# A change to a kernel

A Trainium2 kernel in raw Bass. Each change is traced through the code before it is run; then its result is given, and at the end why.

## The inputs

From the reference program:

~~~python
D_MODEL = 2048
BATCH = 1
SEQ = 256
DEPTH = 1
HEAD_DIM = 128
N_HEADS_DIL = 8
N_HEADS_FOX = 8
D_DIL = N_HEADS_DIL * HEAD_DIM
D_FOX = N_HEADS_FOX * HEAD_DIM
DIL_PATTERNS = ((128, 1), (512, 4), (2048, 16))
MAX_WINDOW = 2048
Q_BLOCK = 128
ROPE_THETA = 500000.0
ROPE_DIM = HEAD_DIM // 4
D_FF = 5632
NORM_EPS = 1e-6
IN_SPLITS = (D_DIL, D_DIL, D_DIL, D_FOX, D_FOX, D_FOX, N_HEADS_FOX, D_MODEL, D_MODEL)
IN_COLS = sum(IN_SPLITS)
kernel_name = "hybrid_dilated_fox_gated_macaron"
_drawn_inputs = setup_inputs
def setup_inputs(seed: int = 0) -> dict:
    key = jax.random.key(seed)
    ks = jax.random.split(key, 20)
    f32 = jnp.float32
    def w(k, shape, fan_in):
        return jax.random.normal(k, shape, f32) * fan_in ** -0.5
    def gain(k):
        return 1.0 + 0.02 * jax.random.normal(k, (DEPTH, D_MODEL), f32)
    return {
        "x": jax.random.normal(ks[0], (BATCH, SEQ, D_MODEL), f32),
        "ffn1_norm": gain(ks[1]),
        "ffn1_w_gate": w(ks[2], (DEPTH, D_MODEL, D_FF), D_MODEL),
        "ffn1_w_up": w(ks[3], (DEPTH, D_MODEL, D_FF), D_MODEL),
        "ffn1_w_down": w(ks[4], (DEPTH, D_FF, D_MODEL), D_FF),
        "mix_norm": gain(ks[5]),
        "w_in": w(ks[6], (DEPTH, D_MODEL, IN_COLS), D_MODEL),
        "b_forget": 4.0 + jax.random.normal(ks[7], (DEPTH, N_HEADS_FOX), f32),
        "b_gate_dil": 0.02 * jax.random.normal(ks[8], (DEPTH, D_MODEL), f32),
        "b_gate_fox": 0.02 * jax.random.normal(ks[9], (DEPTH, D_MODEL), f32),
        "w_proj_dil": w(ks[10], (DEPTH, D_DIL, D_MODEL), D_DIL),
        "w_proj_fox": w(ks[11], (DEPTH, D_FOX, D_MODEL), D_FOX),
        "w_out": w(ks[12], (DEPTH, D_MODEL, D_MODEL), D_MODEL),
        "ffn2_norm": gain(ks[13]),
        "ffn2_w_gate": w(ks[14], (DEPTH, D_MODEL, D_FF), D_MODEL),
        "ffn2_w_up": w(ks[15], (DEPTH, D_MODEL, D_FF), D_MODEL),
        "ffn2_w_down": w(ks[16], (DEPTH, D_FF, D_MODEL), D_FF),
        "final_norm": 1.0 + 0.02 * jax.random.normal(ks[17], (D_MODEL,), f32),
    }
def setup_inputs(seed=0):
    import zlib
    import numpy as np
    out = dict(_drawn_inputs(seed))
    spreads = {}
    factors = {'ffn1_norm': 6.193,
     'mix_norm': 8.0,
     'b_gate_dil': 49.476,
     'b_gate_fox': 47.422,
     'ffn2_norm': 7.144,
     'final_norm': 7.996}
    for name, (base, spread) in spreads.items():
        noise = np.random.default_rng([zlib.crc32(name.encode()), seed]).standard_normal(out[name].shape)
        drawn = base * np.exp(spread * noise) if base else spread * noise
        out[name] = __import__('jax').numpy.asarray(drawn.astype(out[name].dtype))
    for name, factor in factors.items():
        out[name] = (out[name] * factor).astype(out[name].dtype)
    return out
~~~

## The kernel

This version passes the check below. Parts that the changes do not touch are left out, as marked.

~~~python
import numpy as np
import concourse.bass as bass
from concourse import mybir
F32 = mybir.dt.float32
F32R = mybir.dt.float32r
BF16 = mybir.dt.bfloat16
ALU = mybir.AluOpType
ACT = mybir.ActivationFunctionType
AXIS_X = mybir.AxisListType.X
P = 128
SEQ = 256
TT = SEQ // P
D_MODEL = 2048
D_FF = 5632
HEADS = 8
D_MIX = HEADS * P
ROPE_DIM = P // 4
# ... lines 18 to 23 left out
CH = 512
KT = D_MODEL // P
CT = CH // P
NN = D_MODEL // CH
# ... lines 28 to 30 left out
LOADS = 4
FFN_RING, MIX_RING = 6, 4
WIDE, HALF_W, DOWN = 8, 4, 8
FIRST, STEP = 2 * WIDE, 33
FIRST_LOADS, STEP_LOADS = FIRST // 2, 12
STEPS = FF_CHUNKS - 1
FFN_SLABS = FIRST + STEPS * STEP + DOWN
# ... lines 38 to 44 stand in the diff
M_DIRECT_AT, M_DIRECT_GROUP, M_DIRECT_LOADS = (7, 16), 3, (2, 5)
M_PROJ_AT, M_PROJ_LOADS, M_DOWN_AT, MERGE_STEP, MERGE_LOADS = 25, 8, 33, 41, 16
M_FREE = (-6, -4, -2, 0, 5, 7, 9, 14, 16, 18, 23, 25, 27, 29, 31, 33)
M_PAIRS, M_SUMS, M_COMBINED = 3, 12, 5
M_THIRD, M_SPLIT_COUNT = 2, (1, 3, 2)
M_TOKENS_AT = M_PROJ_AT + 3
MERGES = NN - 1
# ... lines 52 to 58 stand in the diff
PAIR_AT, PAIR_GROUPS, PAIR_SLABS = (0, 7, 18), (1, 2, 3), 7
PAIRS = len(PAIR_AT)
DIRECT_AT, DIRECT_GROUP = 14, 0
DOWN_AT = STEP - DOWN
T3, T1, T2, T4 = 0, 1, 2, 3
S1, S2, S3, S4 = 0, 1, 2, 3
PRODUCTS = (("sum", T3), ("gate", 0), ("sum", T1), ("sum", T2), ("up", 1), ("sum", T4), ("gate", 1))
SUM_PLACE = {T3: 0, T2: 0, T1: 1, T4: 1}
SUMS_STEP = 4 * PAIRS
SUMS = SUMS_STEP * STEPS
PAIR_LOADS, DIRECT_LOADS, DOWN_LOADS = ((0, 1), (2, 3), (6, 7)), (4, 5), 8
FREE = (-6, -4, -2, 0, 5, 7, 12, 14, 16, 18, 23, 25)
def step_slab(r):
    for pair, first in enumerate(PAIR_AT):
# ... lines 73 to 78 left out
    for pair, first in enumerate(M_PAIR_AT):
        if first <= r < first + PAIR_SLABS:
            return "paired", pair, r - first
    for d, first in enumerate(M_DIRECT_AT):
# ... lines 83 to 86 left out
F_ROWS = P
C_ID, C_CUM, C_DIL, C_COS, C_SIN, C_TRI, C_END = 0, 128, 384, 768, 832, 896, 1024
def constants():
# ... lines 90 to 99 left out
    for t in range(TT):
        ang = (t * P + p).astype(np.float32)[:, None] * inv_freq[None, :].astype(np.float32)
        at = t * ROPE_DIM
        c[:, C_COS + at:C_COS + at + ROPE_DIM] = np.tile(np.cos(ang), 2)
# ... lines 104 to 106 left out
class Place:
    def __init__(self, start, load, per=0, loads=0, i=None):
        assert load % LOADS == 0 and loads % LOADS == 0
        self.start, self.load, self.per, self.loads, self.i = start, load, per, loads, i
        if start < MIX:
            self.origin, self.ring = 0, FFN_RING
        elif start < FFN2:
            self.origin, self.ring = MIX, MIX_RING
        else:
            self.origin, self.ring = FFN2_ORIGIN, FFN_RING
    def slab(self, offset):
        n = self.start + offset
        return n if self.i is None else self.i * self.per + n
    def slot(self, offset):
        assert self.per % self.ring == 0
        return (self.start + offset - self.origin) % self.ring
    def landed(self, l):
# ... lines 124 to 132 stand in the diff
def first_place(f):
    return Place(FFN_START[f], FFN_LOAD[f])
def step_place(f, s, stride=0, i=None):
    return Place(FFN_START[f] + FIRST + s * STEP, FFN_LOAD[f] + FIRST_LOADS + s * STEP_LOADS,
                 stride * STEP, stride * STEP_LOADS, i)
def last_place(f):
    return Place(FFN_START[f] + LAST, FFN_LOAD[f] + FIRST_LOADS + STEPS * STEP_LOADS)
def build(nc, x, ffn1_norm, ffn1_w_gate, ffn1_w_up, ffn1_w_down, mix_norm, w_in, b_forget,
# ... lines 141 to 148 left out
    in_w, out_w = rows(w_in), rows(w_out)
# ... lines 150 to 152 left out
    def sb(name, shape, dt=F32):
# ... lines 154 to 161 left out
    raw = sb("raw", [P, LOADS, CT, CH])
# ... lines 163 to 166 left out
    hT_lo = sb("hT_lo", [P, CT, SEQ], F32R)
    merge_pairs = nc.alloc_sbuf_tensor_at("merge_pairs", [P, 2, 4, 2, P], F32, offset=hT_at)
    qT_at = nc.sbuf_base
    qT = sb("qT", [P, 2 * HEADS, SEQ])
    kT_at = nc.sbuf_base
    kT = sb("kT", [P, 2 * HEADS, SEQ])
    assert kT_at - qT_at == nc.sbuf_base - kT_at == 2 * HEADS * SEQ * 4
# ... lines 174 to 184 stand in the diff
    merge_lo = nc.alloc_sbuf_tensor_at("merge_lo", [P, 2, 4, 2, P], F32R, offset=v_at + 16 * P * 4)
    merge_at = nc.sbuf_base
    chunk_buf = sb("chunk_buf", [P, TT, CH])
    merge_sum_0 = nc.alloc_sbuf_tensor_at("merge_sum_0", [P, 2, CH], F32, offset=merge_at)
    merge_third = nc.alloc_sbuf_tensor_at("merge_third", [P, 4, 2, P], F32, offset=merge_at)
# ... lines 190 to 193 left out
    gate_buf = sb("gate_buf", [P, 2, TT, CH])
# ... lines 195 to 200 left out
    pair_sums = nc.alloc_sbuf_tensor_at("pair_sums", [P, 4, 2, P], F32, offset=bias_at)
    probs_at = nc.sbuf_base
    partial = sb("partial", [P, 3, CH])
# ... lines 204 to 207 left out
    tab = sb("tab", [P, C_END])
# ... lines 209 to 212 left out
    rope_a = sb("rope_a", [P, TT, CT, ROPE_DIM])
    rope_b_at = nc.sbuf_base
    rope_b = sb("rope_b", [P, TT, CT, ROPE_DIM])
# ... lines 216 to 243 left out
    rstd = sb("rstd", [P, TT])
    rstd_q = sb("rstd_q", [P, TT])
# ... lines 246 to 249 left out
    ps = nc.alloc_psum_tensor("ps", [P, 8, CH], F32)
    A, B, C, T = 0, 2, 4, 6
    SCORES, PROBS_T, QK_T, HEAD_OUT = 4, 5, 6, 7
    M1, M6, M7, M5, GATE, UP1, UP0 = 0, 1, 2, 3, 4, 6, 7
# ... lines 254 to 259 stand in the diff
    def slot_lo(place, offset):
        s = place.slot(offset)
        return w_lo[:, s] if s < MIX_RING else more_lo[:, s - MIX_RING]
    def raw_half(place, offset):
        return raw[:, offset // 2 % LOADS, offset % 2 * 2:offset % 2 * 2 + 2, :]
    def step_source(r):
        kind, pair, o = step_slab(r)
        if kind == "paired":
            what, which = PRODUCTS[o]
            if what == "sum":
                return sums[:, SUM_PLACE[which]], None
            l = PAIR_LOADS[pair][what == "gate"]
# ... lines 272 to 277 stand in the diff
    def merge_source(r):
        kind, which, o = merge_slab(r)
        if kind == "paired":
            what, part = PRODUCTS[o]
            if what == "sum":
                return merge_sums[SUM_PLACE[part]], None
            l = M_PAIR_LOADS[which][what == "gate"]
# ... lines 285 to 287 left out
    ident = tab[:, C_ID:C_ID + P]
    cum = tab[:, C_CUM:C_CUM + 2 * P]
    dil_bias = tab[:, C_DIL:C_DIL + 3 * P]
    def sem(name):
        return nc.alloc_semaphore(name)
    raw_landed = [sem(f"raw_landed{n}") for n in range(LOADS)]
# ... lines 294 to 297 left out
    first_gains_landed = sem("first_gains_landed")
    gains_landed = sem("gains_landed")
    forget_landed = sem("forget_landed")
# ... lines 301 to 306 stand in the diff
    merge_s_lo = sem("merge_s_lo")
    merge_summed = sem("merge_summed")
    merge_m1_copied = sem("merge_m1_copied")
# ... lines 310 to 318 left out
    hi_ready = sem("hi_ready")
    lo_ready = sem("lo_ready")
    slab_done = sem("slab_done")
# ... lines 322 to 331 left out
    rstd_ready = sem("rstd_ready")
# ... lines 333 to 339 left out
    evac = sem("evac")
    rotated = sem("rotated")
    turned = sem("turned")
    qk_raw = sem("qk_raw")
    qk_out = sem("qk_out")
# ... lines 345 to 347 left out
    ft_copied = sem("ft_copied")
# ... lines 349 to 382 left out
    out_ready = [[sem(f"out_ready{t}_{n}") for n in range(NN)] for t in range(TT)]
# ... lines 384 to 386 left out
    COMBINED = 5
    GAINED = {(t, n): TT * n + t + 1 if n < 2 else TT * (1 + t) + n + 1 for n in range(NN) for t in range(TT)}
    HID = {0: 0, "mix": FF_CHUNKS * TT, 1: (FF_CHUNKS + NN) * TT}
# ... lines 390 to 395 stand in the diff
    block = nc.Block()
    with block:
        @block.sync
        def _(sp):
            sp.dma_start(gain_rows[:, :], ffn1_norm.rearrange("l (k p) -> (l k) p", p=P))\
# ... lines 401 to 404 left out
            def load(place, offset, src):
                l = offset // 2
                if place.load + l >= LOADS:
                    sp.wait_ge(lo_ready, place.slab(offset - 2 * LOADS + 2))
                sp.dma_start(raw[:, l % LOADS], src).then_inc(raw_landed[l % LOADS], 16)
            def load_wide(place, offset, w, cols, k_tiles=KT):
                for kk in range(k_tiles // CT):
                    load(place, offset + 2 * kk, w[:, CT * kk:CT * (kk + 1), cols])
# ... lines 413 to 415 left out
            def load_step(place, l, src):
                sp.wait_ge(lo_ready, place.slab(FREE[l]))
                sp.dma_start(raw[:, l % LOADS], src).then_inc(raw_landed[l % LOADS], 16)
            def ffn(f):
                first = first_place(f)
                if f == 0:
                    load_x(0)
                    sp.dma_start(raw[:, 0, 0:2], gate_w[0][:, 0:2, 0:CH]).then_inc(first_half_landed, 16)
                    load_x(1)
                    sp.dma_start(raw[:, 0, 2:4], gate_w[0][:, 2:4, 0:CH]).then_inc(raw_landed[0], 16)
# ... lines 426 to 433 left out
                with sp.Fori(0, STEPS) as i:
# ... lines 435 to 443 left out
                    load_group(PAIR_LOADS[2][0], PAIR_GROUPS[2], up_w)
                    load_group(PAIR_LOADS[2][1], PAIR_GROUPS[2], gate_w)
                    for n in range(NN):
# ... lines 447 to 456 stand in the diff
                    load_wide(place, part * WIDE, in_w, bass.ds(i * CH + (3 + part) * D_MIX, CH))
            def merge(place, n, cols, proj_cols, gd_cols, gf_cols):
                if n is not None:
                    sp.wait_ge(gate_pre, n * (2 * TT))
                for g, b in enumerate((b_gate_dil, b_gate_fox)):
                    sp.dma_start(gate_bias[:, g, :], b[:, cols].broadcast_to([P, CH]))\
# ... lines 463 to 469 left out
            for q in range(MERGES):
                place, n = merge_place(q), q + 1
                gates = (G_COL + D_MODEL + n * CH, G_COL + n * CH)
                sp.wait_ge(gate_pre, n * (2 * TT))
# ... lines 474 to 476 left out
                def load_merge(l, src):
                    sp.wait_ge(lo_ready, place.slab(M_FREE[l]))
                    sp.dma_start(raw[:, l % LOADS], src).then_inc(raw_landed[l % LOADS], 16)
# ... lines 480 to 508 left out
        def scaled(n, t):
            return hidden[:, t] if n % 2 == 0 else partial[:, t]
# ... lines 511 to 514 left out
        def tiles(ap):
            return ap.rearrange("p (k c) -> p k c", c=P)
        @block.tensor
        def _(pe):
            def pe_loop(n):
                return nc.Fori(0, n, engines=(mybir.EngineType.PE,), hint_back_edge=True)
            def slab(place, offset, banks, lhs, k0, first, last):
                hi_w, lo_w = slot_hi(place, offset), slot_lo(place, offset)
                pe.wait_ge(lo_ready, place.slab(offset + 1))
                for j in range(2):
                    for t in range(TT):
                        hi, lo = lhs(k0 + j, t)
                        acc = ps[:, banks[t], :]
                        nc.tensor.matmul(acc, hi, hi_w[:, j], start=first and j == 0, stop=False)
                        nc.tensor.matmul(acc, hi, lo_w[:, j], start=False, stop=False)
                        done = nc.tensor.matmul(acc, lo, hi_w[:, j], start=False,
                                                stop=last and j == 1)
                done.then_inc(slab_done, 1)
            def product(place, offset, bank, lhs, first, last):
                hi_w, lo_w = slot_hi(place, offset), slot_lo(place, offset)
                pe.wait_ge(lo_ready, place.slab(offset + 1))
                acc = ps[:, bank, :]
                for j in range(2):
                    hi, lo = lhs(j)
                    nc.tensor.matmul(acc, hi, hi_w[:, j], start=first and j == 0, stop=False)
                    nc.tensor.matmul(acc, hi, lo_w[:, j], start=False, stop=False)
                    done = nc.tensor.matmul(acc, lo, hi_w[:, j], start=False, stop=last and j == 1)
                done.then_inc(slab_done, 1)
            def of_x(k, t):
                return xT_hi[:, k, tokens(t)], xT_lo[:, k, tokens(t)]
# ... lines 545 to 548 left out
            def wide(place, offset, banks, o):
                slab(place, offset + o, (banks, banks + 1), of_x, 2 * o, o == 0, o == WIDE - 1)
# ... lines 551 to 627 left out
                def of_tile(odd, t):
                    return lambda j: of_x(CT * PAIR_GROUPS[pair] + 2 * j + odd, t)
# ... lines 630 to 634 left out
            def ffn(f, b):
# ... lines 636 to 676 left out
                first = first_place(f)
# ... lines 678 to 689 left out
            def direct_up(place, offset, k0, first, last):
                hi_w, lo_w = slot_hi(place, offset), slot_lo(place, offset)
                pe.wait_ge(lo_ready, place.slab(offset + 1))
                for j in range(2):
                    for t, bank in ((0, UP0), (1, UP1)):
                        hi, lo = of_x(k0 + j, t)
                        acc = ps[:, bank, :]
                        begin = first and j == 0 and t == 1
                        end = last and j == 1 and t == 1
                        nc.tensor.matmul(acc, hi, hi_w[:, j], start=begin, stop=False)
                        nc.tensor.matmul(acc, hi, lo_w[:, j], start=False, stop=False)
                        done = nc.tensor.matmul(acc, lo, hi_w[:, j], start=False, stop=end)
                done.then_inc(slab_done, 1)
            def transpose_qk(t, count, from_sem, from_count):
                pe.wait_ge(from_sem, from_count)
                if t > 0:
                    pe.wait_ge(qk_out, count)
                for k in range(CT):
# ... lines 708 to 713 stand in the diff
                    pe.wait_ge(f_z_ready, TT)
                    pe.wait_ge(qk_out, QK_TILES)
                    pe.wait_ge(tables_round, 3)
                if h == HEADS:
                    pe.wait_ge(qk_out, 2 * QK_TILES)
# ... lines 719 to 725 left out
                if h < HEADS:
                    mm(early, q[:, 0:P], k[:, 0:P], start=True, stop=True)
                    done = mm(late, q[:, P:2 * P], k, start=True, stop=True)
                else:
# ... lines 730 to 735 left out
                    done = mm(diag, ident_b[:, :], tri_b[:, :], start=False, stop=True)
                done.then_inc(scores, 1)
            def sum_forget():
                pe.wait_ge(f_neg_split, 1)
                pe.wait_ge(tables_round, 3)
                for t in range(TT):
                    for part in (f_neg_hi, f_neg_lo):
                        done = nc.tensor.matmul(ps[0:F_ROWS, HEAD_OUT, t * P:SEQ], part[:, t],
                                                cum_r[:, 0:SEQ - t * P], start=t == 0 and part is f_neg_hi,
                                                stop=t == 1 and part is f_neg_lo)
                done.then_inc(f_summed, 1)
# ... lines 747 to 779 left out
            nc.tensor.transpose(ps[:, C, 0:KT], gain_rows[:, :], ident[0:KT, 0:KT]).then_inc(gains_raw, 1)
# ... lines 781 to 788 left out
            def forget_chunk(n):
                acc = ps[0:2 * HEADS, B, 0:SEQ]
                pe.wait_ge(xt_lo, (NN + n + 1) * TT)
                for k in range(n * CT, (n + 1) * CT):
                    nc.tensor.matmul(acc, f_both[:, k], xT_hi[:, k], start=k == 0, stop=False)
                    done = nc.tensor.matmul(acc, f_both[:, k], xT_lo[:, k], start=False, stop=k == KT - 1)
                if n == NN - 1:
                    done.then_inc(ft_done, 1)
            pe.wait_ge(f_split_lo, 1)
# ... lines 798 to 826 stand in the diff
                                                ident[0:2 * HEADS, 0:2 * HEADS]).then_inc(f_done, 1)
                    if e == SUM_FORGET:
                        sum_forget()
                    if part > 0 and o in (2, 4):
                        t = o // 2 - 1
                        transpose_qk(t, QK_TILES + (half * 2 + part - 1) * TT + t, evac,
# ... lines 833 to 843 left out
            for g, banks in enumerate((A, B)):
                pe.wait_ge(evac, 2 * QKV_TILES - (1 - g) * TT)
# ... lines 846 to 866 left out
                def of_tile(p, odd, t):
                    return lambda j: of_x(CT * M_PAIR_GROUPS[p] + 2 * j + odd, t)
# ... lines 869 to 924 left out
        def _(act):
# ... lines 926 to 929 left out
            def round_slab(place, offset):
                if place.start == 0 and offset == 0:
                    act.wait_ge(first_half_landed, 16)
                elif offset % 2 == 0 or place.start == 0 and offset == 1:
                    act.wait_ge(raw_landed[offset // 2 % LOADS], place.landed(offset // 2))
                n = place.start + offset
                if place.origin <= n < place.origin + MIX_RING and n >= MIX:
                    act.wait_ge(slab_done, n - (5 if place.origin == MIX else MIX_RING - 1))
                elif n >= place.origin + place.ring:
                    act.wait_ge(slab_done, place.slab(offset - place.ring + 1))
                nc.scalar.activation(slot_hi(place, offset), raw_half(place, offset),
                                     ACT.Copy).then_inc(hi_ready, 1)
# ... lines 942 to 1089 left out
            def end_down(place):
# ... lines 1091 to 1099 left out
                for t in range(TT):
# ... lines 1101 to 1107 left out
                    for n in (1, 3):
                        act.wait_ge(gained, GAINED[t, n])
                        nc.scalar.activation(y_gain[:, t, chunk(n)], y_gain[:, t, chunk(n)], ACT.Copy,
                                             scale=rstd[:, t:t + 1]).then_inc(out_ready[t][n], 1)
# ... lines 1112 to 1126 left out
            def evacuate(place, offset, part, banks, v_cols):
                act.wait_ge(rstd_ready, 2)
                act.wait_ge(slab_done, place.slab(offset))
                for t in range(TT):
                    dst = chunk_buf[:, t] if part < 2 else v_sb[:, t, v_cols]
                    factor = (rstd_q if part == 0 else rstd)[:, t:t + 1]
                    nc.scalar.activation(dst, ps[:, banks + t], ACT.Copy, scale=factor)\
                      .then_inc(evac, 1)
            def copy_qk(part, heads, t, count):
# ... lines 1136 to 1151 stand in the diff
                    act.wait_ge(head_out, h + 1)
                    nc.scalar.activation(yT_hi[:, h], ps[:, HEAD_OUT, 0:SEQ], ACT.Copy).then_inc(y_hi, 1)
                if 1 <= s <= HEADS:
                    h = h0 + s - 1
                    act.wait_ge(pt_raw, h + 1)
                    nc.scalar.activation(probsT[:, :], ps[:, PROBS_T, 0:3 * P], ACT.Copy)\
                      .then_inc(pt_copied, 1)
                if s < HEADS:
                    h = h0 + s
                    act.wait_ge(rowmax, (h + 1) * TT)
                    for t, cols in enumerate((slice(0, P), slice(P, 3 * P))):
                        source = biased[:, cols] if h < HEADS else ps[:, SCORES, cols]
                        nc.scalar.activation(probs[:, cols], source, ACT.Exp,
                                             bias=neg_max[:, t:t + 1],
                                             accum_out=denom[:, t:t + 1]).then_inc(exped, 1)
            place = mix_place(FOX)
            for c in range(6):
                half, part = divmod(c, 3)
# ... lines 1170 to 1175 stand in the diff
                        act.wait_ge(f_exp, 1)
                        nc.scalar.activation(f_soft[:, :, :], f_soft[:, :, :], ACT.Ln, bias=1.0)\
                          .then_inc(f_soft_ready, 1)
                    if e == SUM_FORGET + 2:
                        act.wait_ge(f_summed, 1)
                        nc.scalar.activation(f_rows[:, :], ps[0:F_ROWS, HEAD_OUT, 0:SEQ],
                                             ACT.Copy).then_inc(f_rows_hi, 1)
# ... lines 1183 to 1196 left out
            def round_merge(q, offset):
# ... lines 1198 to 1203 left out
                src, l = merge_source(offset)
                if l is None:
                    kind, pair, o = merge_slab(offset)
                    act.wait_ge(merge_summed, q * M_SUMS + 4 * pair + PRODUCTS[o][1] + 1)
# ... lines 1208 to 1266 left out
        def _(dve):
            chain = [0]
            def link(done):
                chain[0] += 1
                done.then_inc(small, 1)
                dve.wait_ge(small, chain[0])
            def split_slab(place, offset):
                dve.wait_ge(hi_ready, place.slab(offset + 1))
                nc.vector.tensor_tensor(slot_lo(place, offset), raw_half(place, offset),
                                        slot_hi(place, offset).bitcast(F32), ALU.subtract).then_inc(lo_ready, 1)
# ... lines 1277 to 1497 left out
            def end_down(place):
# ... lines 1499 to 1507 left out
                for t in range(TT):
# ... lines 1509 to 1534 left out
                    for n in (0, 2):
                        dve.wait_ge(gained, GAINED[t, n])
                        nc.vector.tensor_scalar(y_gain[:, t, chunk(n)], y_gain[:, t, chunk(n)],
                                                rstd[:, t:t + 1], None, ALU.mult).then_inc(out_ready[t][n], 1)
            nc.vector.memset(inv_denom[:, :], 0.0).then_inc(added, 2)
            dve.wait_ge(gains_raw, 1)
            nc.vector.tensor_copy(gains[:, 0:KT], ps[:, C, 0:KT]).then_inc(gains_ready, 1)
# ... lines 1542 to 1552 left out
            nc.vector.tensor_copy(gains[:, KT:3 * KT], ps[:, C + 1, 0:2 * KT]).then_inc(gains_ready, 1)
# ... lines 1554 to 1556 left out
            for o in (4, 5):
                split_slab(first_place(0), o)
            for t in range(TT):
                split_x(0, 3, t)
            ffn(0, 0)
            take_mean(1)
# ... lines 1563 to 1589 stand in the diff
                    dve.wait_ge(y_hi, h + 1)
                    nc.vector.tensor_tensor(yT_lo[:, h], ps[:, HEAD_OUT, 0:SEQ], yT_hi[:, h].bitcast(F32),
                                            ALU.subtract).then_inc(y_lo, 1)
                if s < HEADS:
                    h = h0 + s
                    dve.wait_ge(scores, h + 1)
                    if h < HEADS:
                        nc.vector.tensor_tensor(biased[:, :], ps[:, SCORES, 0:3 * P], dil_bias,
                                                ALU.add).then_inc(score_biased, 1)
                        dve.wait_ge(score_biased, h + 1)
                    for t, cols in enumerate((slice(0, P), slice(P, 3 * P))):
                        source = biased[:, cols] if h < HEADS else ps[:, SCORES, cols]
                        nc.vector.tensor_reduce(neg_max[:, t:t + 1], source, AXIS_X,
                                                ALU.max, negate=True).then_inc(rowmax, 1)
            def normalise(h):
                dve.wait_ge(exped, (h + 1) * TT)
                link(nc.vector.reciprocal(inv_denom[:, :], denom[:, :]))
                for t, cols in enumerate((slice(0, P), slice(P, 3 * P))):
                    nc.vector.tensor_scalar(probs[:, cols], probs[:, cols], inv_denom[:, t:t + 1], None,
                                            ALU.mult).then_inc(normed, 1)
            place = mix_place(FOX)
            for e in range(2 * QKV_STEP):
                split_slab(place, e + MIX_RING)
                if e == 1:
                    for t in range(TT):
                        dve.wait_ge(f_done, t + 1)
                        nc.vector.scalar_tensor_tensor(f_part[:, t], ps[:, C + t, HEADS:2 * HEADS],
                                                       rstd[:, t:t + 1], f_bias[:, :], ALU.mult,
                                                       ALU.add).then_inc(f_part_ready, 1)
                        dve.wait_ge(f_part_ready, t + 1)
                        nc.vector.scalar_tensor_tensor(f_z[:, t], ps[:, C + t, 0:HEADS], rstd[:, t:t + 1],
                                                       f_part[:, t], ALU.mult, ALU.add).then_inc(f_z_ready, 1)
# ... lines 1622 to 1845 left out
~~~

## The check

Each version is built for the chip and then run in the instruction-level simulator with its race detector on. The run must end, and the outputs must be finite and agree with the reference within bounds. A version can fail by a data race, a semaphore race, a deadlock, NaN or inf, wrong values, a read of memory that it has not written, or a refusal by the build. The simulator fills memory that was never written with NaN and refuses most reads of bytes that still belong to an earlier tile.

## Change 1, to the kernel above

~~~diff
--- before.py
+++ after.py
@@ -38,7 +38,16 @@
 FFN_LOADS = FIRST_LOADS + STEPS * STEP_LOADS + DOWN // 2
 MIX = FFN_SLABS
 QKV_STEP = 3 * WIDE
-FOX = MIX + 2 * QKV_STEP
+D_SLABS, D_LOADS = (19, 19, 22), 8
+D_PAIRS = len(D_SLABS)
+D_FIRST = tuple(sum(D_SLABS[:c]) for c in range(D_PAIRS))
+D_TOTAL = sum(D_SLABS)
+_QK = (((6, 3, (3, 4)),), ((0, 0, 0), (2, 1, 1), (4, 2, 2)), ((13, 0, 5), (15, 1, 6), (17, 2, 7)))
+_V = (((2, 3, (1, 2)), (11, 2, (4, 5))), ((0, 0, 0), (9, 1, 3)), ((18, 0, 6), (20, 1, 7)))
+D_SEVEN, D_GATE, D_UP = zip(_QK, _QK, _V)
+D_FREE = ((-6, -4, -2, 0, 2, 4, 6, 11), (-6, -4, -2, 0, 2, 4, 6, 11), (-6, -4, -2, 0, 2, 7, 9, 11))
+D_SUMS, D_COMBINED = (0, 4, 8), 5
+FOX = MIX + D_TOTAL
 MERGE = FOX + 2 * QKV_STEP
 MERGE_FIRST = 2 * WIDE + 2 * HALF_W
 M_PAIR_AT, M_PAIR_GROUPS, M_PAIR_LOADS = (0, 9, 18), (0, 1, 2), ((0, 1), (3, 4), (6, 7))
@@ -52,7 +61,8 @@
 MERGE_LAST = MERGE + MERGE_FIRST + MERGES * MERGE_STEP
 FFN2 = MERGE_LAST + DOWN
 FFN2_ORIGIN = FFN2 - (FFN2 - MIX) % MIX_RING
-MIX_LOADS = (MERGE + MERGE_FIRST - MIX) // 2 + MERGES * MERGE_LOADS + DOWN // 2
+DIL_LOADS = D_PAIRS * D_LOADS
+MIX_LOADS = DIL_LOADS + (MERGE + MERGE_FIRST - FOX) // 2 + MERGES * MERGE_LOADS + DOWN // 2
 FFN_START = (0, FFN2)
 FFN_LOAD = (0, FFN_LOADS + MIX_LOADS)
 LAST = FIRST + STEPS * STEP
@@ -124,9 +134,20 @@
         n = ((self.load + l) // LOADS + 1) * 16
         return n if self.i is None else self.i * (self.loads // LOADS * 16) + n
 def mix_place(start, per=0, i=None):
-    return Place(start, FFN_LOADS + (start - MIX) // 2, per, per // 2, i)
+    return Place(start, FFN_LOADS + (DIL_LOADS + (start - FOX) // 2 if start >= FOX else 0), per, per // 2, i)
+def dil_place(c):
+    return Place(MIX + D_FIRST[c], FFN_LOADS + c * D_LOADS)
+def dil_slab(e):
+    c = max(c for c in range(D_PAIRS) if D_FIRST[c] <= e)
+    r = e - D_FIRST[c]
+    for s, (first, group, loads) in enumerate(D_SEVEN[c]):
+        if first <= r < first + PAIR_SLABS:
+            return c, r, ("paired", s, r - first)
+    for first, group, l in D_GATE[c] + D_UP[c]:
+        if first <= r < first + 2:
+            return c, r, ("direct", l, r - first)
 def merge_place(q):
-    load = FFN_LOADS + (MERGE + MERGE_FIRST - MIX) // 2 + q * MERGE_LOADS
+    load = FFN_LOADS + DIL_LOADS + (MERGE + MERGE_FIRST - FOX) // 2 + q * MERGE_LOADS
     return Place(MERGE + MERGE_FIRST + q * MERGE_STEP, load)
 def last_merge_place():
     return Place(MERGE_LAST, merge_place(MERGES).load)
@@ -174,11 +195,19 @@
     yT_hi = nc.alloc_sbuf_tensor_at("yT_hi", [P, 2 * HEADS, SEQ], F32R, offset=qT_at)
     yT_lo = nc.alloc_sbuf_tensor_at("yT_lo", [P, 2 * HEADS, SEQ], F32R, offset=kT_at)
     sums = nc.alloc_sbuf_tensor_at("sums", [P, 2, 2, CH], F32, offset=qT_at)
+    fox_half = HEADS * SEQ * 4
+    dil_sums = nc.alloc_sbuf_tensor_at("dil_sums", [P, 2, 2, CH], F32, offset=qT_at + fox_half)
+    third_hi = nc.alloc_sbuf_tensor_at("third_hi", [P, 4, 2, P], F32R, offset=kT_at + fox_half)
+    third_lo = nc.alloc_sbuf_tensor_at("third_lo", [P, 4, 2, P], F32R, offset=kT_at + fox_half + 8 * P * 4)
+    assert 2 * 2 * CH * 4 * 2 == 2 * 8 * P * 4 * 2 == 2 * fox_half
     pair_at, pair_size = qT_at + 4 * CH * 4, 8 * PAIRS * P * 4
     pair_hi = nc.alloc_sbuf_tensor_at("pair_hi", [P, 4, 2 * PAIRS, P], F32R, offset=pair_at)
     pair_lo = nc.alloc_sbuf_tensor_at("pair_lo", [P, 4, 2 * PAIRS, P], F32R, offset=pair_at + pair_size)
     v_at = nc.sbuf_base
     v_sb = sb("v_sb", [P, TT, 2 * D_MIX])
+    second_hi = nc.alloc_sbuf_tensor_at("second_hi", [P, 4, 2, P], F32R, offset=v_at + D_MIX * 4)
+    second_lo = nc.alloc_sbuf_tensor_at("second_lo", [P, 4, 2, P], F32R, offset=v_at + 3 * D_MIX * 4)
+    assert 8 * P == D_MIX
     more_hi = nc.alloc_sbuf_tensor_at("more_hi", [P, 2, 2, CH], F32R, offset=v_at)
     more_lo = nc.alloc_sbuf_tensor_at("more_lo", [P, 2, 2, CH], F32R, offset=v_at + 4 * CH * 4)
     merge_hi = nc.alloc_sbuf_tensor_at("merge_hi", [P, 2, 4, 2, P], F32R, offset=v_at)
@@ -254,6 +283,8 @@
     DOWN_BANKS = (0, 2, 6, 4)
     FIRST_UP = 4
     PART_M1, PART_U3, PART_U2 = 0, 1, 2
+    D_GATES, D_M1, D_M6, D_M7, D_M5, D_UP1, D_UP0 = 0, 2, 3, 4, 5, 6, 7
+    DIL_TOKENS = {3: (third_hi, third_lo), 2: (second_hi, second_lo)}
     def slot_hi(place, offset):
         s = place.slot(offset)
         return w_hi[:, s] if s < MIX_RING else more_hi[:, s - MIX_RING]
@@ -272,6 +303,15 @@
             return raw[:, l % LOADS, which::2, :], l
         l = DIRECT_LOADS[o // 2] if kind == "direct" else DOWN_LOADS + o // 2
         return raw[:, l % LOADS, o % 2 * 2:o % 2 * 2 + 2, :], l
+    def dil_source(e):
+        c, r, (kind, which, o) = dil_slab(e)
+        if kind == "paired":
+            what, part = PRODUCTS[o]
+            if what == "sum":
+                return dil_sums[:, SUM_PLACE[part]], None
+            l = D_SEVEN[c][which][2][what == "gate"]
+            return raw[:, l % LOADS, part::2, :], l
+        return raw[:, which % LOADS, o * 2:o * 2 + 2, :], which
     merge_sums = (merge_sum_0[:, :, :], merge_sum_1[:, :, :])
     def third_sums(x):
         return x[:, :, :].rearrange("p (g a b) c -> p g a b c", a=2, b=2)[:, 0:3, :, 0, P:2 * P]
@@ -301,6 +341,12 @@
     gate_bias_landed = sem("gate_bias_landed")
     final_gain_landed = sem("final_gain_landed")
     stored = sem("stored")
+    dil_s_ready = sem("dil_s_ready")
+    dil_s_hi = sem("dil_s_hi")
+    dil_s_lo = sem("dil_s_lo")
+    dil_summed = sem("dil_summed")
+    dil_m1_copied = sem("dil_m1_copied")
+    dil_combined = sem("dil_combined")
     merge_x_ready = sem("merge_x_ready")
     merge_s_ready = sem("merge_s_ready")
     merge_s_hi = sem("merge_s_hi")
@@ -390,6 +436,7 @@
     QK_TILES = 2 * 2 * TT
     QKV_TILES = 3 * 2 * TT
     SUM_FORGET = 6
+    DIL_TURNS = ((), (0, 1, 3, 4), (0, 1, 4, 6))
     DIL_SLOTS = {4 + 4 * s: s for s in range(HEADS + 2)}
     FOX_SLOTS = {2 * s: s for s in range(HEADS + 2)}
     last_merge = last_merge_place()
@@ -447,10 +494,20 @@
                         load_step(place, DOWN_LOADS + n, down_w[f][:, bass.ds(i * CT, CT), n * CH:(n + 1) * CH])
                 load_down(last_place(f), 0, down_w[f], slice((FF_CHUNKS - 1) * CT, FF_CHUNKS * CT))
             ffn(0)
-            with sp.Fori(0, 2) as i:
-                place = mix_place(MIX, QKV_STEP, i)
-                for part in range(3):
-                    load_wide(place, part * WIDE, in_w, bass.ds(i * CH + part * D_MIX, CH))
+            for c in range(D_PAIRS):
+                place = dil_place(c)
+                gate_col, up_col = (c * CH, D_MIX + c * CH) if c < 2 else (2 * D_MIX, 2 * D_MIX + CH)
+                loads = {}
+                for first, group, (up_l, gate_l) in D_SEVEN[c]:
+                    loads[up_l], loads[gate_l] = (group, up_col), (group, gate_col)
+                for col, slabs in ((gate_col, D_GATE[c]), (up_col, D_UP[c])):
+                    for first, group, l in slabs:
+                        loads[l] = (group, col)
+                for l in range(D_LOADS):
+                    group, col = loads[l]
+                    sp.wait_ge(lo_ready, place.slab(D_FREE[c][l]))
+                    sp.dma_start(raw[:, l % LOADS], in_w[:, CT * group:CT * (group + 1), col:col + CH])\
+                      .then_inc(raw_landed[l % LOADS], 16)
             with sp.Fori(0, 2) as i:
                 place = mix_place(FOX, QKV_STEP, i)
                 for part in range(3):
@@ -708,6 +765,68 @@
                     done = nc.tensor.transpose(ps[:, QK_T, k * P:(k + 1) * P],
                                                chunk_buf[:, t, k * P:(k + 1) * P], ident)
                 done.then_inc(qk_raw, 1)
+            def transpose_dil(n):
+                part, t = n // TT, n % TT
+                pe.wait_ge(rotated, 2 * (part + 1))
+                if n > 0:
+                    pe.wait_ge(qk_out, n)
+                source = gate_buf[:, part % 2, t if part % 2 == 0 else 1 - t]
+                for k in range(CT):
+                    done = nc.tensor.transpose(ps[:, QK_T, k * P:(k + 1) * P],
+                                               source[:, k * P:(k + 1) * P], ident)
+                done.then_inc(qk_raw, 1)
+            def dil_pair(c):
+                place = dil_place(c)
+                def of_sums(group, s):
+                    hi, lo = DIL_TOKENS[group]
+                    return lambda j: (hi[:, s, j], lo[:, s, j])
+                def of_tile(group, odd, t):
+                    return lambda j: of_x(CT * group + 2 * j + odd, t)
+                def gate_slab(r, group, o):
+                    slab(place, r, (D_GATES, D_GATES + 1), of_x, CT * group + 2 * o, r == 0, False)
+                def up_slab(r, group, o):
+                    hi_w, lo_w = slot_hi(place, r), slot_lo(place, r)
+                    pe.wait_ge(lo_ready, place.slab(r + 1))
+                    for j in range(2):
+                        for t, bank in ((0, D_UP0), (1, D_UP1)):
+                            hi, lo = of_x(CT * group + 2 * o + j, t)
+                            acc = ps[:, bank, :]
+                            begin = r == D_UP[c][0][0] and j == 0 and t == 1
+                            end = r == D_SLABS[c] - 1 and j == 1
+                            nc.tensor.matmul(acc, hi, hi_w[:, j], start=begin, stop=False)
+                            nc.tensor.matmul(acc, hi, lo_w[:, j], start=False, stop=False)
+                            done = nc.tensor.matmul(acc, lo, hi_w[:, j], start=False, stop=end)
+                    done.then_inc(slab_done, 1)
+                def seven_slab(s, group, o):
+                    bank, lhs = ((D_M7, of_sums(group, S3)), (D_M1, of_tile(group, 0, 0)),
+                                 (D_M5, of_sums(group, S1)), (D_M6, of_sums(group, S2)),
+                                 (D_UP0, of_sums(group, S4)), (D_GATES + 1, of_tile(group, 1, 1)),
+                                 (D_GATES, of_tile(group, 1, 0)))[o]
+                    if s == 0 and o == 0:
+                        pe.wait_ge(ft_copied, 1)
+                    if o == 0:
+                        pe.wait_ge(dil_s_lo, 1 if group == 3 else 2)
+                    if s == 0 and o == 4:
+                        pe.wait_ge(dil_combined, c * D_COMBINED)
+                    product(place, D_SEVEN[c][s][0] + o, bank, lhs, s == 0 and bank > D_GATES + 1,
+                            s == len(D_SEVEN[c]) - 1 and bank != D_UP0)
+                if c > 0:
+                    pe.wait_ge(dil_combined, c * D_COMBINED - 1)
+                for r in range(D_SLABS[c]):
+                    for first, group, l in D_GATE[c]:
+                        if first <= r < first + 2:
+                            gate_slab(r, group, r - first)
+                    for first, group, l in D_UP[c]:
+                        if first <= r < first + 2:
+                            up_slab(r, group, r - first)
+                    for s, (first, group, loads) in enumerate(D_SEVEN[c]):
+                        if first <= r < first + PAIR_SLABS:
+                            seven_slab(s, group, r - first)
+                    if c == 0 and r == 1:
+                        forget_chunk(2)
+                        forget_chunk(3)
+                    if r in DIL_TURNS[c]:
+                        transpose_dil((c - 1) * 2 * TT + DIL_TURNS[c].index(r))
             def head_scores(h):
                 q, k = qT[:, h, :], kT[:, h, :]
                 if h == 0:
@@ -798,29 +917,21 @@
             for n in range(2):
                 forget_chunk(n)
             transpose_x(1, NN - 1)
-            for i in range(2):
-                place = mix_place(MIX + i * QKV_STEP)
-                for part, banks in enumerate((A, B, C)):
-                    if i == 0 and part == 1:
-                        pe.wait_ge(ft_copied, 1)
-                    for o in range(WIDE):
-                        wide(place, part * WIDE, banks, o)
-                        if i == 0 and part == 0 and o == 1:
-                            forget_chunk(2)
-                            forget_chunk(3)
-                        if part > 0 and o in (2, 4):
-                            t = o // 2 - 1
-                            transpose_qk(t, i * (2 * TT) + ((part - 1) * TT + t), rotated, i * 4 + 2 * part)
+            for c in range(D_PAIRS):
+                dil_pair(c)
             place = mix_place(FOX)
             for c in range(6):
                 half, part = divmod(c, 3)
                 banks = A if c % 2 == 0 else B
-                pe.wait_ge(evac, QKV_TILES + (c - 1) * TT)
+                if c == 0:
+                    pe.wait_ge(dil_combined, D_PAIRS * D_COMBINED - 1)
+                else:
+                    pe.wait_ge(evac, QKV_TILES + (c - 1) * TT)
                 for o in range(WIDE):
                     e = c * WIDE + o
                     wide(place, c * WIDE, banks, o)
                     if e == 1:
-                        pe.wait_ge(evac, QKV_TILES)
+                        pe.wait_ge(dil_combined, D_PAIRS * D_COMBINED)
                         pe.wait_ge(ft_copied, 1)
                         for t in range(TT):
                             nc.tensor.transpose(ps[:, C + t, 0:2 * HEADS], f_T[:, tokens(t)],
@@ -1136,16 +1247,50 @@
                 act.wait_ge(qk_raw, count + 1)
                 nc.scalar.activation((qT, kT)[part][:, heads, tokens(t)], tiles(ps[:, QK_T]),
                                      ACT.Copy).then_inc(qk_out, 1)
-            with act.Fori(0, 2) as i:
-                place = mix_place(MIX, QKV_STEP, i)
-                for part, banks in enumerate((A, B, C)):
-                    for o in range(WIDE):
-                        round_slab(place, part * WIDE + o + MIX_RING)
-                        if part > 0 and o in (2, 4):
-                            t = o // 2 - 1
-                            copy_qk(part - 1, bass.ds(i * CT, CT), t, i * (2 * TT) + ((part - 1) * TT + t))
-                        if o == WIDE - 1:
-                            evacuate(place, (part + 1) * WIDE, part, banks, bass.ds(i * CH, CH))
+            def round_dil(e):
+                if e >= D_TOTAL:
+                    round_slab(mix_place(FOX), e - D_TOTAL)
+                    return
+                c, r, (kind, which, o) = dil_slab(e)
+                place = dil_place(c)
+                src, l = dil_source(e)
+                if l is None:
+                    act.wait_ge(dil_summed, D_SUMS[c] + 4 * which + PRODUCTS[o][1] + 1)
+                else:
+                    act.wait_ge(raw_landed[l % LOADS], place.landed(l))
+                act.wait_ge(slab_done, place.slab(r - MIX_RING + 1))
+                nc.scalar.activation(slot_hi(place, r), src, ACT.Copy).then_inc(hi_ready, 1)
+            def round_tokens_of(group, count):
+                act.wait_ge(dil_s_ready, count)
+                nc.scalar.activation(DIL_TOKENS[group][0][:, :, :, :], pair_sums[:, :, :, :],
+                                     ACT.Copy).then_inc(dil_s_hi, 1)
+            def evacuate_dil(c, up):
+                act.wait_ge(rstd_ready, 2)
+                act.wait_ge(dil_combined, c * D_COMBINED + 4 + up)
+                factor = rstd if c == 2 or up else rstd_q
+                for t in range(TT):
+                    src = gate_buf[:, up, 1 - t if up else t]
+                    dst = v_sb[:, t, up * CH:(up + 1) * CH] if c == 2 else src
+                    nc.scalar.activation(dst, src, ACT.Copy, scale=factor[:, t:t + 1]).then_inc(evac, 1)
+            for e in range(D_TOTAL):
+                round_dil(e + MIX_RING)
+                c, r, _ = dil_slab(e)
+                place = dil_place(c)
+                last = D_SEVEN[c][-1][0]
+                if c == 0 and r == 1:
+                    round_tokens_of(3, 1)
+                if c == 1 and r == 4:
+                    round_tokens_of(2, 2)
+                if c > 0 and r == 0:
+                    evacuate_dil(c - 1, 1)
+                if r in DIL_TURNS[c]:
+                    n = (c - 1) * 2 * TT + DIL_TURNS[c].index(r)
+                    copy_qk(n // TT % 2, slice((c - 1) * CT, c * CT), n % TT, n)
+                if r == last + 3:
+                    act.wait_ge(slab_done, place.slab(last + 2))
+                    nc.scalar.activation(partial[:, PART_M1], ps[:, D_M1], ACT.Copy).then_inc(dil_m1_copied, 1)
+                if r == last + PAIR_SLABS + 1:
+                    evacuate_dil(c, 0)
             def attend(s, h0):
                 if s >= 2:
                     h = h0 + s - 2
@@ -1170,6 +1315,8 @@
                 for o in range(WIDE):
                     e = c * WIDE + o
                     round_slab(place, e + MIX_RING)
+                    if e == 0:
+                        evacuate_dil(D_PAIRS - 1, 1)
                     if e == 1:
                         act.wait_ge(f_abs_ready, 1)
                         nc.scalar.activation(f_soft[:, :, :], f_abs[:, :, :], ACT.Exp).then_inc(f_exp, 1)
@@ -1563,27 +1710,110 @@
             take_rstd(1)
             dve.wait_ge(ft_done, 1)
             nc.vector.tensor_copy(f_T[:, :], ps[0:2 * HEADS, B, 0:SEQ]).then_inc(ft_copied, 1)
-            def rotate(count, turn):
-                dve.wait_ge(evac, count)
-                heads = chunk_buf[:, :, :].rearrange("p t (h c) -> p t h c", c=P)
+            def rotate(n):
+                dve.wait_ge(evac, (n + 1) * TT)
+                heads = gate_buf[:, n % 2].rearrange("p t (h c) -> p t h c", c=P)
                 both = heads[:, :, :, 0:ROPE_DIM]
-                shape = [P, TT, CT, ROPE_DIM]
-                cos, sin = (tab[:, c:c + TT * ROPE_DIM].rearrange("p (t c) -> p t c", t=TT).unsqueeze(2)
-                            .broadcast_to(shape) for c in (C_COS, C_SIN))
-                nc.vector.tensor_tensor(rope_a[:, :, :, :], both, cos, ALU.mult).then_inc(turned, 1)
-                nc.vector.tensor_tensor(rope_b[:, :, :, :], both, sin, ALU.mult).then_inc(turned, 1)
-                dve.wait_ge(turned, turn)
+                shape = [P, CT, ROPE_DIM]
+                for t in range(TT):
+                    at = t if n % 2 == 0 else 1 - t
+                    cos, sin = (tab[:, c + t * ROPE_DIM:c + (t + 1) * ROPE_DIM].unsqueeze(1).broadcast_to(shape)
+                                for c in (C_COS, C_SIN))
+                    nc.vector.tensor_tensor(rope_a[:, at], both[:, at], cos, ALU.mult).then_inc(turned, 1)
+                    nc.vector.tensor_tensor(rope_b[:, at], both[:, at], sin, ALU.mult).then_inc(turned, 1)
+                dve.wait_ge(turned, (n + 1) * 2 * TT)
                 nc.vector.tensor_tensor(heads[:, :, :, 0:HALF], rope_a[:, :, :, 0:HALF],
                                         rope_b[:, :, :, HALF:ROPE_DIM], ALU.add).then_inc(rotated, 1)
                 nc.vector.tensor_tensor(heads[:, :, :, HALF:ROPE_DIM], rope_a[:, :, :, HALF:ROPE_DIM],
                                         rope_b[:, :, :, 0:HALF], ALU.add).then_inc(rotated, 1)
-            with dve.Fori(0, 2) as i:
-                place = mix_place(MIX, QKV_STEP, i)
-                for o in range(QKV_STEP):
-                    split_slab(place, o + MIX_RING)
-                    if o in (WIDE - 1, 2 * WIDE - 1):
-                        part = o // WIDE
-                        rotate(i * (3 * TT) + (part + 1) * TT, i * 4 + (part + 1) * 2)
+            def dil_sum(c, s, which):
+                place, at, (up_l, gate_l) = dil_place(c), D_SEVEN[c][s][0], D_SEVEN[c][s][2]
+                up, gate = raw[:, up_l % LOADS], raw[:, gate_l % LOADS]
+                done = D_SUMS[c] + 4 * s
+                out = dil_sums[:, SUM_PLACE[which]]
+                if which == T3:
+                    dve.wait_ge(lo_ready, place.slab(at - 2))
+                    dve.wait_ge(raw_landed[up_l % LOADS], place.landed(up_l))
+                    made = nc.vector.tensor_tensor(out, up[:, 1::2, :], up[:, 0::2, :], ALU.subtract)
+                if which == T1:
+                    dve.wait_ge(lo_ready, place.slab(at - 1))
+                    dve.wait_ge(raw_landed[gate_l % LOADS], place.landed(gate_l))
+                    made = nc.vector.tensor_tensor(out, up[:, 0::2, :], gate[:, 0::2, :], ALU.subtract)
+                if which == T2:
+                    dve.wait_ge(lo_ready, place.slab(at + 1))
+                    dve.wait_ge(dil_summed, done + T3 + 1)
+                    made = nc.vector.tensor_tensor(out, dil_sums[:, SUM_PLACE[T3]], gate[:, 0::2, :], ALU.add)
+                if which == T4:
+                    dve.wait_ge(lo_ready, place.slab(at + 3))
+                    dve.wait_ge(dil_summed, done + T2 + 1)
+                    made = nc.vector.tensor_tensor(out, gate[:, 1::2, :], dil_sums[:, SUM_PLACE[T2]], ALU.subtract)
+                made.then_inc(dil_summed, 1)
+            def split_dil(e):
+                if e >= D_TOTAL:
+                    split_slab(mix_place(FOX), e - D_TOTAL)
+                    return
+                c, r, (kind, which, o) = dil_slab(e)
+                place = dil_place(c)
+                if kind == "paired" and o in (1, 2, 4):
+                    dil_sum(c, which, {1: T1, 2: T2, 4: T4}[o])
+                for s, (first, group, loads) in enumerate(D_SEVEN[c]):
+                    if r + 1 == first:
+                        dil_sum(c, s, T3)
+                dve.wait_ge(hi_ready, place.slab(r + 1))
+                nc.vector.tensor_tensor(slot_lo(place, r), dil_source(e)[0],
+                                        slot_hi(place, r).bitcast(F32), ALU.subtract).then_inc(lo_ready, 1)
+            def sum_tokens_of(group, count):
+                x0, x1 = (tiles(scaled(group, t)) for t in range(TT))
+                link(nc.vector.tensor_tensor(pair_sums[:, S1], x1[:, 0::2], x1[:, 1::2], ALU.add))
+                nc.vector.tensor_tensor(pair_sums[:, S3], x0[:, 0::2], x1[:, 0::2], ALU.subtract)
+                link(nc.vector.tensor_tensor(pair_sums[:, S2], pair_sums[:, S1], x0[:, 0::2], ALU.subtract))
+                nc.vector.tensor_tensor(pair_sums[:, S4], x0[:, 1::2], pair_sums[:, S2],
+                                        ALU.subtract).then_inc(dil_s_ready, 1)
+                dve.wait_ge(dil_s_ready, count)
+            def split_tokens_of(group, count):
+                dve.wait_ge(dil_s_hi, count)
+                hi, lo = DIL_TOKENS[group]
+                nc.vector.tensor_tensor(lo[:, :, :, :], pair_sums[:, :, :, :], hi[:, :, :, :].bitcast(F32),
+                                        ALU.subtract).then_inc(dil_s_lo, 1)
+            for e in range(D_TOTAL):
+                split_dil(e + MIX_RING)
+                c, r, _ = dil_slab(e)
+                place, merged, last = dil_place(c), c * D_COMBINED, D_SEVEN[c][-1][0]
+                u3, u2 = partial[:, PART_U3], partial[:, PART_U2]
+                if c == 0 and r == 0:
+                    sum_tokens_of(3, 1)
+                if c == 0 and r == 2:
+                    split_tokens_of(3, 1)
+                if c == 1 and r == 3:
+                    dve.wait_ge(dil_s_lo, 1)
+                    sum_tokens_of(2, 2)
+                if c == 1 and r == 5:
+                    split_tokens_of(2, 2)
+                if c > 0 and r == 1:
+                    rotate(2 * c - 1)
+                if r == last + 4:
+                    dve.wait_ge(dil_m1_copied, c + 1)
+                    dve.wait_ge(slab_done, place.slab(last + 4))
+                    nc.vector.tensor_tensor(u2, ps[:, D_M6], partial[:, PART_M1], ALU.add).then_inc(dil_combined, 1)
+                    dve.wait_ge(dil_combined, merged + 1)
+                    nc.vector.tensor_tensor(u3, ps[:, D_M7], u2, ALU.add).then_inc(dil_combined, 1)
+                if r == last + 6:
+                    dve.wait_ge(dil_combined, merged + 2)
+                    if c > 0:
+                        dve.wait_ge(qk_out, c * 2 * TT)
+                    nc.vector.tensor_tensor(gate_buf[:, 1], ps[:, D_M5:D_M5 + 1].broadcast_to([P, TT, CH]),
+                                            partial[:, PART_U3:PART_U2 + 1], ALU.add).then_inc(dil_combined, 1)
+                if r == last + PAIR_SLABS:
+                    dve.wait_ge(slab_done, place.slab(last + PAIR_SLABS))
+                    nc.vector.tensor_tensor(gate_buf[:, 0], ps[:, D_GATES:D_GATES + TT],
+                                            partial[:, PART_M1:PART_U3 + 1], ALU.add).then_inc(dil_combined, 1)
+                if c < 2 and r == last + PAIR_SLABS + 3:
+                    rotate(2 * c)
+                if r == D_SLABS[c] - 1:
+                    dve.wait_ge(slab_done, place.slab(D_SLABS[c]))
+                    dve.wait_ge(dil_combined, merged + 3)
+                    nc.vector.tensor_tensor(gate_buf[:, 1], ps[:, D_UP1:D_UP1 + TT], gate_buf[:, 1],
+                                            ALU.add).then_inc(dil_combined, 1)
             def attend(s, h0):
                 if s >= 2:
                     h = h0 + s - 2
~~~

### Trace

1. Hunks, in order.
 - Constants: QKV's dilated half becomes three column pairs of 19, 19 and 22 slabs, 8 loads each. FOX = MIX + 60.
 - Places: `dil_place` and `dil_slab` are new; the load bases shift by 24.
 - SBUF aliases: `dil_sums`, `third_hi`/`third_lo` and `second_hi`/`second_lo` sit in the FOX halves of `qT`, `kT` and `v_sb`.
 - Banks: gates 0 and 1, M1 2, M6 3, M7 4, M5 5, UP1 6, UP0 7. `dil_source` is added.
 - Six semaphores and `DIL_TURNS` are added.
 - sync: 24 loads gated by `D_FREE`.
 - PE: `transpose_dil` and `dil_pair` replace the two-trip wide loop.
 - ACT: `round_dil`, `evacuate_dil`, the M1 copy.
 - DVE: `dil_sum`, `split_dil`, token sums, combines, `rotate(n)`.

2. Tables. `zip(_QK, _QK, _V)` gives D_SEVEN = (X0, X0, V0), D_GATE = (X1, X1, V1), D_UP = (X2, X2, V2). For c=0 and c=1 the gate slabs are 0-5, the seven 6-12, up 13-18: 19 slabs. For c=2: gate 0-1, seven 2-8, gate 9-10, seven 11-17, up 18-21: 22 slabs. Sixty slabs is a multiple of ring 4, and 24 loads is a multiple of 4, so the `Place` assertion and slots hold. Slabs 0-3 come from loads 0 and 1 in plain halves, which is also what `raw_half` addresses.

3. Does a load overwrite raw data still in use? c=0 load 7 takes slot 3 from load 3, whose last reader is "up" at slab 10; the gate is 11. c=1 load 0 takes slot 0 from load 4, last used at slab 12; 19-6 = 13. c=2 load 5 replaces load 1, last read at slab 6; the gate is 7. Load 6 replaces load 2, last slab 8; gate 9. FOX offset 0 waits for slab 16 of c=2, just after "up" at 15. All are closed by `sp.wait_ge(lo_ready, place.slab(D_FREE[c][l]))` or the FOX counterpart.

4. Sums. T3 and T2 share place 0, T1 and T4 share place 1. T2 waits `place.slab(at + 1)`, so slab T3 has been split; T4 waits `at + 3`, so T1 has been split. Increments come as T3, T1, T2, T4, matching `PRODUCTS[o][1] + 1`, with bases 0, 4, 8, 12. Closed.

5. Algebra, with A = tokens and B = (gate, up). T2 = B22 - B12 + B11, and T4 = B21 - T2 is the negated Winograd term, so C21 = U3 + A22·T4. Gates get M1 + M2 and U3 + that term. `gate_buf[:, 1]` becomes (U3+M5, U2+M5), which is tiles (1, 0), agreeing with banks 6 = UP1 and 7 = UP0, and with the `1 - t` indices. The values are consistent.

6. Aliases. `dil_sums` overlaps ffn1's `pair_hi`. Its first write, T3 of c=0, waits `lo_ready` at MIX+4. Slab MIX+3 is the last of the pre-rounded four: its rounding waits `n - 5`, i.e. only MIX-2. Is that enough against ffn1's reads of `pair_hi`? The last `DOWN` = 8 ffn slabs follow the final paired products, so slab_done at MIX-2 is past them. `second_hi` (bytes 4096-8191 of `v_sb`) overlaps `more_hi`, but is written only in c=1. No fault is shown here.

7. Counts. `evac` receives 3 pairs x 2 x 2 = 12 = QKV_TILES, the base FOX uses. `dil_combined` receives 5 per pair: u2, u3, M5+U, gates, final up. The split of the group 3 token sums increments `dil_s_lo` to 1 and that of group 2 to 2, each before its reader.

8. Bank reuse on entering c=1. PE waits `pe.wait_ge(dil_combined, c * D_COMBINED - 1)`, which is 4: the gate combine at r=13. Banks 0 and 1 are then free. Bank 7 is guarded by `if s == 0 and o == 4: pe.wait_ge(dil_combined, c * D_COMBINED)`. Who guards bank 6? Its first new writer is not UP1 at slab 13 but `transpose_dil`, since `QK_T` is 6 and `DIL_TURNS[1]` starts with r=0.

9. For n=0, `transpose_dil` waits `rotated >= 2` and nothing on `qk_out`. On DVE, `rotate(0)` runs at c=0, r = 6+7+3 = 16. The fifth combine, reading `ps[:, D_UP1:D_UP1 + TT]` (banks 6 and 7), runs at r = 18, two trips later. So `rotated >= 2` does not cover it.

10. Could another wait before the transpose cover it? The slab before it, c=1 r=0, is global slab 19 and needs `lo_ready` MIX+20, which DVE gives at e=15, also before e=18. ACT's `evacuate_dil(0, 1)` does wait `dil_combined` 5, and `copy_qk` for n=0 follows it, so n=1 (`qk_out >= 1`) is ordered. The n=0 transpose itself precedes that copy and stays unordered.

11. Timing at that point: with slab_done at 19, ACT rounds slab 22, DVE splits it and then starts the combine, while PE does twelve matmuls and then four transposes into bank 6. The spans are comparable, and no semaphore decides. The Trainium skill's PSUM page says two engines touching one bank and quadrant together raise a collision; here the bytes also coincide, so a transpose can replace up-projection sums before DVE reads them.

12. The same happens at c=2 r=0: n=4 waits `rotated >= 6` (made at c=1 r=16) and `qk_out >= 4`, both before combine 10 at c=1 r=18. FOX is sound: its e==1 waits for the full 15 before using bank 4.

13. Deadlock test: c=1 r=1 on PE needs `qk_out` 1, made by ACT at e=19 once slab_done is 20 and combine 5 is in; DVE needs only slab_done 19 for it. `rotate(1)` needs `evac` 4, from the same ACT trip. The c=1 wait `qk_out >= 4` at r=12 follows turns at 0, 1, 3, 4. No cycle appears.

14. Weighing: shapes, loads, sums and counts close. The unordered PE write of bank 6 at c=1 r=0 against the DVE read of the fifth combine is present on every schedule as a missing order; wrong values would be only its possible consequence. A data race is forecast to be reported first.

Verdict before the run: it fails with a data race (chance of passing: 7 in 100).

### Result

The version failed with a data race.

~~~text
PsumBankConflict: PSUM bank conflict (core 0): DVE READ(ps) and the earlier PE WRITE(ps) both use PSUM bank 6, partitions 0-31, and nothing orders them: the earlier instruction is PE instruction #3396 and engine DVE is only synchronized with PE instructions through #3380.
Prior Instruction I-2838 :  PE Matmult out=[dt.float32@ps_set+3456:[[4096, 128], [1, 128]]] in=[dt.float32@tab_set:[[1024, 128], [1, 128]], dt.float32@gate_buf_set+384:[[2048, 128], [1, 128]]] start_tensor_calc=True stop_tensor_calc=True is_transpose=True tile_size=(128, 128) tile_position=(0, 0)  update:S[qk_raw]++1
Current Instruction I-12319 : DVE TensorTensor wait:S[dil_combined]>=3 out=[dt.float32@gate_buf_set+1024:[[2048, 128], [1, 1024]]] in=[dt.float32@ps_set+3072:[[4096, 128], [1, 1024]], dt.float32@gate_buf_set+1024:[[2048, 128], [1, 1024]]] op=AluOpType.add  update:S[dil_combined]++1
~~~

## Trying a fix

Step 9, with steps 10 to 12, found this fault. The PE transpose updating `qk_raw` writes bank 6 at `ps` offset 3456; the DVE read from 3072 is the fifth combine, waiting only `dil_combined` >= 3. A repair can hold each pair's transposes until `D_UP1` has been combined, at 5 and 10.

~~~diff
--- before.py
+++ after.py
@@ -769,4 +769,5 @@
                 part, t = n // TT, n % TT
                 pe.wait_ge(rotated, 2 * (part + 1))
+                pe.wait_ge(dil_combined, (n // (2 * TT) + 1) * D_COMBINED)
                 if n > 0:
                     pe.wait_ge(qk_out, n)
~~~

For n 0 to 3 the new wait asks for 5, for n 4 to 7 for 10, so both first transposes follow the DVE read of bank 6. The fifth combine needs only the finished slabs of its own pair, and ACT rounds the slab before it with the same count, so no cycle forms. What remains is a fault in the many new aliases and banks that this one hid; none is visible in the printed lines. Chance of passing: 80 in 100.

The patched version passed the check.

The run confirms that the transposes needed the order after the fifth combine, and the check also reported nothing behind that fault; the patched version was not run on a chip. It is a cure. The fifth combine does not wait only for `dil_combined` >= 3, as the try has it: the code before it also waits for `slab_done` at the end of its own pair, and that is the #3380 of the message. The wait binds for n=0 and n=4; for the other turns `qk_out` already gave the order through ACT. Given up is the overlap of those two transposes, and of PE's next slab, with the combine. No other place needs the same wait.

## Why change 1 failed

The rule is in the Trainium skill's PSUM page: a TensorE write and a VectorE access in the same bank and quadrant at once raise `PSUM_COLLISION`, with wrong read data. Before the change `transpose_qk` also used bank 6, but the QKV accumulators stood in banks 0 to 5, so no wait for an accumulator's read was needed. If a transpose wins outright, the K sums of token tile 1 are overwritten. A chip is exposed too; that is not run.

The trace in hindsight. Steps 8 to 11 decided it. Step 11's "twelve matmuls and then four transposes" is 16 instructions, which is the distance between the two PE instruction numbers of the message. Step 12's second instance is the same fault, and the patched version waits for 10 there. Step 1's "the load bases shift by 24" does not hold as worded: the dilated half took (FOX - MIX) // 2 = 24 loads before and takes `DIL_LOADS` = 24 now, so the load bases of FOX and merge keep their values, while the slab numbers from FOX on move by 12. Step 11's "up-projection sums" is the wrong name: in the first two pairs `up_col` is `D_MIX + c * CH`, the K columns, so `D_UP1` holds K sums. The patched version's pass settles, for the simulator, the aliases, counts and cycle doubts of steps 3 to 7 and 13. Step 6's clearance of `pair_hi` leans on ffn PE lines that are left out.

To carry over. When a change moves accumulators onto a PSUM bank that another writer already uses as scratch, check that each of the two is ordered, directly or through other waits, after the last read of what the other left in that bank and quadrant. A wait for the writer's own source data gives that order only if the source was made after that read.
